# A change to a kernel

A Trainium2 kernel in raw Bass. Each change is traced through the code before it is run; then its result is given, and at the end why.

## The inputs

From the reference program:

~~~python
D_MODEL = 1024
BATCH = 1
SEQ = 128
DEPTH = 2
DEC_BATCH = 1
DEC_SEQ = 256
PAST_LEN = 128
GRID_W = 64
CHUNK = 128
Q_BLOCK = 128
EPS = 1e-6
H_SSD = 8
P_SSD = 64
D_SSD = H_SSD * P_SSD
G_SSD = 2
N_SSD = 64
CONV_W = 5
CONV_DIM = D_SSD + 2 * G_SSD * N_SSD
SSD_PROJ = D_SSD + CONV_DIM + 2 * H_SSD
H_RET = 4
DK_RET = 64
DV_RET = 64
D_RET = H_RET * DV_RET
RET_PROJ = 2 * H_RET * DK_RET + 2 * H_RET * DV_RET
H_MLA = 4
Q_RANK = 256
KV_RANK = 128
NOPE_DIM = 64
ROPE_DIM = 32
V_DIM = 64
D_MLA = H_MLA * V_DIM
MLA_PROJ = Q_RANK + KV_RANK + ROPE_DIM
ROPE_BASE = 10000.0
D_MIX = D_SSD + D_RET + D_MLA
D_IN = SSD_PROJ + RET_PROJ + MLA_PROJ
D_FF = -(-8 * D_MODEL // (3 * 256)) * 256
kernel_name = 'hybrid_ssd_retention_mla_diffusion_step'
~~~

The reference program's inputs, by name, type and shape:

~~~text
x_prompt: float32 [1, 128, 1024]
x_sample: float32 [1, 256, 1024]
c: float32 [1, 1024]
state_ssd: float32 [1, 2, 2, 8, 64, 64]
state_ret: float32 [1, 2, 2, 4, 64, 64]
cache_mla_ckv: float32 [1, 2, 128, 128]
cache_mla_krope: float32 [1, 2, 128, 32]
c_ctx: float32 [1024]
w_ada: float32 [2, 1024, 6144]
b_ada: float32 [2, 6144]
norm1_w: float32 [2, 1024]
w_in: float32 [2, 1024, 2736]
ssd_conv_w: float32 [2, 5, 768]
ssd_conv_b: float32 [2, 768]
ssd_dt_bias: float32 [2, 2, 8]
ssd_A_log: float32 [2, 2, 8]
ssd_D: float32 [2, 8]
ssd_norm_w: float32 [2, 512]
ret_decay_logit: float32 [2, 2, 4]
ret_gn_w: float32 [2, 256]
mla_q_norm_w: float32 [2, 256]
mla_w_uq: float32 [2, 256, 384]
mla_kv_norm_w: float32 [2, 128]
mla_w_ukv: float32 [2, 128, 512]
w_out: float32 [2, 1024, 1024]
norm2_w: float32 [2, 1024]
ffn_w1: float32 [2, 1024, 5632]
ffn_w2: float32 [2, 2816, 1024]
final_norm_w: float32 [1024]
~~~

## The kernel

This version passes the check below. Parts that the changes do not touch are left out, as marked.

~~~python
from contextlib import ExitStack
import numpy as np
import concourse.bass as bass
# ... lines 4 to 9 stand in the diff
P = 128
D = 1024
KD = D // P
DEPTH = 2
CTX, LAT = 128, 256
T = CTX + LAT
NCH = T // P
EPS = 1e-6
HS, HSG, NS = 8, 4, 64
HR, HM = 4, 4
RANKQ, RANKKV, ROPE, NOPE = 256, 128, 32, 64
# ... lines 21 to 27 left out
CS = (0, 132, 260)
# ... lines 29 to 38 left out
def ada_order():
    turns = [(0, 1)]
    for layer in range(DEPTH):
        first = 6 * layer
        turns += [(first + 2,), (first + 3, first + 4)] + [(p,) for p in range(first + 5, min(first + 8, 6 * DEPTH))]
    return [(p, k) for turn in turns for k in range(KD) for p in turn]
assert DEPTH == 2
def columns(*widths):
    return np.concatenate([[0], np.cumsum(widths)]).tolist()
# ... lines 48 to 57 stand in the diff
def program(nc, x_d, const_d, small_d, win_d, wdt_d, wout_d, wf1_d, wf2_d, wada_d, y_d, sssd_d, sret_d, ckv_d, kr_d):
    with ExitStack() as ctx:
        def sb(name, shape, dt=F32, stack=ctx):
            return stack.enter_context(nc.sbuf_tensor(name, shape, dt))
        def sem(name):
            return ctx.enter_context(nc.semaphore(name))
# ... lines 64 to 79 left out
        zeroed = sem("zeroed")
        cond_ready = sem("cond_ready")
        fact1 = sem("fact1")
# ... lines 83 to 88 stand in the diff
        gsq_ready = sem("gsq_ready")
        ms_ready = sem("ms_ready")
        ln_ready = sem("ln_ready")
# ... lines 92 to 99 left out
        v_ready = sem("v_ready")
# ... lines 101 to 106 left out
        cum_ready = sem("cum_ready")
# ... lines 108 to 111 left out
        st_ps = sem("st_ps")
        ssd_state = sem("ssd_state")
        score_ps = sem("score_ps")
        stm_ready = sem("stm_ready")
        row_ps = sem("row_ps")
        ec_ready = sem("ec_ready")
        qsc_ready = sem("qsc_ready")
# ... lines 119 to 125 stand in the diff
        ssd_gated = sem("ssd_gated")
        rexp_ready = sem("rexp_ready")
        rmat_ready = sem("rmat_ready")
        kv_ps = sem("kv_ps")
        kv_ready = sem("kv_ready")
        rvt_ready = sem("rvt_ready")
# ... lines 132 to 179 left out
        small = sb("small", [P, SMALLW])
        const = sb("const", [P, CONSTW])
        cond = sb("cond", [P, KD, CW])
# ... lines 183 to 188 stand in the diff
        with ExitStack() as region:
            hid_hi, hid_lo = (sb(n, [P, KF, T], F32R, region) for n in ("hid_hi", "hid_lo"))
        with ExitStack() as region:
            sq = sb("sq", [P, KD, T], F32, region)
            adaf = sb("adaf", [P, 3, 4, D], F32, region)
        with ExitStack() as region:
            u = sb("u", [P, 16, T], F32, region)
# ... lines 196 to 208 stand in the diff
            att = sb("att", [P, 4, NATT], F32, region)
            ter = sb("ter", [P, 2, HR], F32, region)
            cdr = sb("cdr", [P, 4], F32, region)
# ... lines 212 to 224 stand in the diff
            rq = [upad[:, 2 * d:2 * d + 2, 2:2 + CTX] for d in range(2)]
            kvt, qr = xt, ew[:, :, 0:2, :]
            rp = ew[:, :, 2:4, :]
            vtr = [stm[:, b].rearrange("p g i -> p (g i)") for b in range(2)]
            ry, ry2 = (xt[:].rearrange("p c n -> p (c n)")[:, b * 2 * T:(b + 1) * 2 * T]
                       .rearrange("p (m t) -> p m t", m=2) for b in range(2))
            with ExitStack() as part:
                kh = sb("kh", [P, HM, 512], F32, part)
                sb("attention_gap", [P, 6 * CONVT + NCH * 512 - HM * 512], F32, part)
                ck = sb("ck", [P, 512], F32, part)
                kr = sb("kr", [P, 512], F32, part)
                vm = sb("vm", [P, 4, 256], F32, part)
# ... lines 237 to 242 stand in the diff
            return small[:, k:k + n]
        def spread(ap, n, shape):
            return ap.unsqueeze(len(shape)).to_broadcast([P, *shape[1:], n])
        def over(ap, n):
            return ap.unsqueeze(1).to_broadcast([ap.shape[0], n, ap.shape[1]])
        ident, ones = cc(K_ID), cc(K_ONE)
        tri = (cc(K_U), cc(K_L))
        after = (cc(K_SL), cc(K_SU))
# ... lines 251 to 260 left out
        def _(sp):
            def load_ada(p, k, w=1):
                for half in range(w):
                    b = k * w + half
                    sp.wait_ge(ada_used, p * KD + b + 1)
                    sp.dma_start(adas[:, b % 4, :], wada_d[p * KD + b]).then_inc(ada_in[b % 4], 16)
            def load_w(L, n, j, dst, src):
                sp.wait_ge(w_split, L * NB + n + 1)
                sp.dma_start(dst, src).then_inc(stage_in[j], 16)
            sp.dma_start(const[:], const_d).then_inc(const_in, 16)
            sp.dma_start(x[:], x_d).then_inc(x_in, 16)
            with sp.Fori(0, DEPTH) as L:
                load_w(L, 0, 0, stage[:, 0, 0:P], wdt_d[L])
                load_w(L, 1, 1, stage[:, 1, :], win_d[L * (N_WIN - 1)])
                sp.wait_ge(rstd_ready, L * RSTD + 1)
                sp.dma_start(small[:], small_d[L]).then_inc(small_in, 16)
                for n in range(2, N_WIN):
                    load_w(L, n, n % 2, stage[:, n % 2, :], win_d[L * (N_WIN - 1) + (n - 1)])
# ... lines 279 to 285 stand in the diff
                for k in range(KD):
                    load_ada(L * 6 + 3, k, 2)
                sp.wait_ge(ret_state, L * 4 + 2)
                sp.dma_start(sret_d[L], rout[:].rearrange("p a b c -> p (a b c)")).then_inc(stored, 16)
                sp.wait_ge(ck_ready, L * 3 + 3)
                sp.dma_start(ckv_d[L], ck[:, 0:CTX]).then_inc(stored, 16)
                sp.dma_start(kr_d[L], u[KR0:KR0 + ROPE, U_KR, 0:CTX]).then_inc(stored, 16)
# ... lines 293 to 301 left out
                with sp.Fori(0, 3 - L * 2) as t:
                    i, p, turn = beside_ffn(L, t)
                    load_up(i)
                    sp.wait_ge(rstd_ready, L * RSTD + 7)
# ... lines 306 to 312 left out
            for k in range(0, KD, 2):
                sp.wait_ge(y_ready, k + 2)
                sp.dma_start(y_d[:, k:k + 2, :], sq[:, k:k + 2, :]).then_inc(stored, 16)
            sp.wait_ge(stored, 16 * (4 * DEPTH + KD // 2))
        @block.tensor
        def _(pe):
            mm, tp = nc.tensor.matmul, nc.tensor.transpose
# ... lines 320 to 365 left out
            with pe.Fori(0, DEPTH) as L:
# ... lines 367 to 388 left out
                for c in range(NCH):
                    last = tp(ps[:, 5, c * 16:c * 16 + 16], nt[0:16, 0, c * P:c * P + P], const[0:16, K_ID:K_ID + 16])
                last.then_inc(dt_tr, 1)
                win_block(3)
                pe.wait_ge(loga_ready, L * 2 + 2)
                for d in range(2):
# ... lines 395 to 407 stand in the diff
                    last.then_inc(tr_ps, 1)
                turn_values(0, 6)
                turn_values(1, 7)
                for c in range(NCH):
                    last = tp(ps[:, 5, P + c * P:P + c * P + P], v[:, 4, CS[c]:CS[c] + P], ident)
# ... lines 413 to 415 left out
                win_block(5)
                pe.wait_ge(tr_ready, L * 4 + 4)
# ... lines 418 to 427 stand in the diff
                        rows = slice(g * 64, g * 64 + 64)
                        if q:
                            pe.wait_ge(stm_ready, L * 12 + 2 * q)
                        mm(ps[:, 7, 0:P], v[rows, 4, CS[c]:CS[c] + P], v[rows, 5, CS[c]:CS[c] + P],
                           start=True, stop=True).then_inc(score_ps, 1)
# ... lines 433 to 451 stand in the diff
                                    last = tp(ps[:, 5 + cr, t * P:t * P + P], u[:, U_RK + t, cr * P:cr * P + P], ident)
                                last.then_inc(kv_ps, 1)
                        if q == 0:
# ... lines 455 to 486 stand in the diff
                    for r in range(HR):
                        o = (r % 2) * 64
                        last = mm(ps[o:o + 64, 5 + s % 2, (r // 2) * 64:(r // 2) * 64 + 64],
                                  kvt[:, c, r * 64:r * 64 + 64], vtr[s % 2][:, r * 64:r * 64 + 64], start=True, stop=True)
# ... lines 491 to 496 left out
                for c in range(NCH):
                    if c:
                        pe.wait_ge(rprob_ready, L * 3 + c)
                    for r in range(HR):
                        rows = slice((r % 2) * 64, (r % 2) * 64 + 64)
# ... lines 502 to 512 left out
                    for r in range(HR):
                        rows = slice((r % 2) * 64, (r % 2) * 64 + 64)
# ... lines 515 to 517 left out
                        if c:
                            for d in range(2):
                                if (c, d) in ((1, 0), (2, 1)):
                                    st = small[rows, C_H0R + d * 128 + m * 64:C_H0R + d * 128 + m * 64 + 64]
                                else:
                                    st = hr[rows, d, m, :]
# ... lines 524 to 527 left out
                mm(ps[hrow, 5, 0:LAT], perm, u[hrow, U_KR, CTX:T], start=True, stop=True).then_inc(krot_ps, 1)
# ... lines 529 to 685 left out
        def _(act):
            f = nc.scalar.activation
            def split_hi(L, n, j, width=BLK):
                act.wait_ge(w_used, L * NB + n + 1)
                act.wait_ge(stage_in[j], in_stage(L, n))
                f(whi[:, j, 0:width], stage[:, j, 0:width], ACT.Copy).then_inc(w_hi, 1)
# ... lines 692 to 696 left out
            def split_hi_at(L, i, k, j, width=BLK):
                act.wait_ge(w_used, L * NB + i * 2 + (k + 1))
                act.wait_ge(stage_in[j], in_stage(L, (i, k)))
                f(whi[:, j, 0:width], stage[:, j, 0:width], ACT.Copy).then_inc(w_hi, 1)
            def rstd(val, src, width, inv):
# ... lines 702 to 706 left out
                f(y, y, ACT.Exp, scale=-0.5).then_inc(y0_ready, 1)
            def square(k):
                f(sq[:, k, :], x[:, k, :], ACT.Square).then_inc(sq_ready, 1)
            def modulate(L, half):
                a, b = (8, 0) if half == 0 else (32, 24)
                act.wait_ge(fact1 if half == 0 else fact2, L * 2 + 2)
                for k in range(KD):
                    act.wait_ge(xn_ready, L * 16 + (half * KD + k + 1))
                    for st, t0, t1 in ((1, CTX, T), (0, 0, CTX))[:1 + k % 2]:
                        f(sq[:, k, t0:t1], sq[:, k, t0:t1], ACT.Identity, bias=modl[:, b + k, st:st + 1],
                          scale=modl[:, a + k, st:st + 1]).then_inc(h_whole, 1)
                    act.wait_ge(h_whole, L * 32 + half * 16 + 2 * k + 2)
                    f(h_hi[:, k, :], sq[:, k, :], ACT.Copy).then_inc(h_hi_ready, 1)
                    if half == 1 and k == 3:
                        split_hi(L, N_WIN + 5, 1)
                    if half == 0 and k == 3:
                        act.wait_ge(stage_in[0], in_stage(L, 2))
                        f(whi[:, 0, :], stage[:, 0, :], ACT.Copy).then_inc(w_hi, 1)
            def ffn_tile(L, i, j, width):
                act.wait_ge(w_used, L * NB + i * 2 + (j + N_WIN + N_WOUT + 3))
                act.wait_ge(hid_ready, L * N_F1 + i * 2 + (j + 1))
                f(ny[:, j, :], ps[:, 2 * j, 0:T], ACT.Silu).then_inc(silu_ready, 1)
                split_hi_at(L, i, N_WIN + N_WOUT + j + 2, j, width)
                act.wait_ge(hid_ready, L * N_F1 + i * 2 + (j + 3))
                f(hid_hi[:, bass.ds(i * 2 + j, 1), :], nt[:, j:j + 1, :], ACT.Copy).then_inc(hid_hi_ready, 1)
            def mix_high(L, k, src):
                if k < 6:
                    act.wait_ge(mix_src, L * 6 + k + 1)
                f(h_hi[:, k, :], src, ACT.Copy).then_inc(mix_hi, 1)
# ... lines 736 to 742 left out
            f(cond[:, :, 0:2], cc(K_COND, 2 * KD).rearrange("p (k s) -> p k s", s=2), ACT.Silu).then_inc(cond_ready, 1)
# ... lines 744 to 747 left out
            with act.Fori(0, DEPTH) as L:
                act.wait_ge(w_used, L * NB + 1)
                act.wait_ge(stage_in[0], in_stage(L, 0))
                f(dthi[:], stage[:, 0, 0:P], ACT.Copy).then_inc(w_hi, 1)
# ... lines 752 to 754 left out
                def silu_channels(t):
                    act.wait_ge(conv_ready, L * 6 + t + 1)
                    f(v[:, t, :], v[:, t, :], ACT.Silu, bias=sc(C_CB + t)).then_inc(v_ready, 1)
# ... lines 758 to 773 left out
                f(expa[:], sc(C_ALOG, 16), ACT.Exp).then_inc(exps_ready, 1)
# ... lines 775 to 777 left out
                f(sps[:], spp[:], ACT.Exp, scale=-1.0).then_inc(exps_ready, 1)
                win_out(3)
# ... lines 780 to 789 stand in the diff
                    f(xt[:, c, :], ps[:, 6 + c, :], ACT.Copy).then_inc(tr_ready, 1)
                act.wait_ge(tr_ps, L * 4 + 3)
                f(bt[:].rearrange("p c n -> p (c n)"), ps[:, 5, P:P + T], ACT.Copy).then_inc(tr_ready, 1)
                act.wait_ge(tr_ps, L * 4 + 4)
                f(xt[:, 2, :], ps[:, 0, :], ACT.Copy).then_inc(tr_ready, 1)
                win_out(5)
                for c in range(NCH):
# ... lines 797 to 815 stand in the diff
                                    f(rmt[d][:, r % 2, r // 2, :], cc((K_PF, K_PB)[d]), ACT.Exp,
                                      scale=lg[:, d * HR + r:d * HR + r + 1])
                                for m in range(2):
                                    f(rq[d][:, m, :], cc((K_IP, K_IB)[d]), ACT.Exp,
                                      scale=lg[:, 8 + 2 * m + d:9 + 2 * m + d])
                                f(ter[:, d, :], lg[:, d * HR:d * HR + HR], ACT.Exp, scale=cc(K_PC + d, 1))
                            f(cdr[:], lg[:, 8:12], ACT.Exp, scale=float(P)).then_inc(rexp_ready, 1)
# ... lines 823 to 828 left out
                f(ck[:, P:2 * P], sc(C_CKV, P), ACT.Copy).then_inc(ck_ready, 1)
                f(kr[rrow, 0:CTX], u[rrow, U_KR, 0:CTX], ACT.Copy).then_inc(kr_ready, 1)
                f(kr[rrow, CTX:2 * P], small[rrow, C_KR:C_KR + P], ACT.Copy).then_inc(kr_ready, 1)
# ... lines 832 to 840 left out
                for h in range(HM):
                    act.wait_ge(q_ps, L * HM + h + 1)
                    f(qh[0:96, h, :], ps[0:96, 2 + h % 2, 0:T], ACT.Copy).then_inc(q_taken, 1)
# ... lines 844 to 847 left out
                for h in range(HM):
                    act.wait_ge(k_ps, L * HM + h + 1)
                    f(kh[0:64, h, :], ps[0:64, 2 + h % 2, 0:512], ACT.Copy).then_inc(k_ready, 1)
                for kt in range(4):
                    act.wait_ge(vm_ps, L * 4 + kt + 1)
                    f(vm[:, kt, :], ps[:, 2 if kt % 2 else 7, 0:256], ACT.Copy).then_inc(vm_ready, 1)
                for i in range(NATT + 2):
# ... lines 855 to 861 left out
                    if i >= 2:
# ... lines 863 to 867 left out
                        f(pt[:, a % 2, 0:nk * P], ps[:, 2 + a % 2, 0:nk * P], ACT.Copy).then_inc(pt_ready, 1)
# ... lines 869 to 892 left out
                def down_split(i, m):
                    for j in range(2):
# ... lines 895 to 897 left out
                        f(whi[:, j, 0:F2BLK], stage[:, j, 0:F2BLK], ACT.Copy).then_inc(w_hi, 1)
# ... lines 899 to 917 left out
        def _(dve):
            steps = [0]
            tt, ts, stt = nc.vector.tensor_tensor, nc.vector.tensor_scalar, nc.vector.scalar_tensor_tensor
            def step(L, ins):
                steps[0] += 1
                ins.then_inc(dve_step, 1)
                dve.wait_ge(dve_step, (0 if L is None else L * DVE_STEPS) + steps[0])
# ... lines 925 to 944 left out
            def rstd(L, val, src, width, inv):
# ... lines 946 to 951 left out
                stt(n, t, 1.5, y, ALU.add, ALU.mult).then_inc(rstd_ready, 1)
                dve.wait_ge(rstd_ready, val + 1)
            def normed(L, half):
                def scaled(k):
                    tt(sq[:, k, :], x[:, k, :], nv[:, 0, :], ALU.mult).then_inc(xn_ready, 1)
# ... lines 957 to 959 left out
                for k in range(KD):
                    if k % 2 == 0:
                        dve.wait_ge(xn_ready, L * 16 + (half * KD + k + 1))
                        ts(sq[:, k, 0:CTX], sq[:, k, 0:CTX], modl[:, a + k, 0:1], modl[:, b + k, 0:1], ALU.mult,
                           ALU.add).then_inc(h_whole, 1)
                    if k + 2 < KD:
                        scaled(k + 2)
                    if k == KD - 1:
                        dve.wait_ge(w_split, L * NB + (2 if half == 0 else N_WIN + 5) + 3)
                    dve.wait_ge(h_hi_ready, L * 16 + (half * KD + k + 1))
                    tt(h_lo[:, k, :], sq[:, k, :], h_hi[:, k, :].bitcast(F32), ALU.subtract).then_inc(h_ready, 1)
            def mix_low(L, k, src):
                dve.wait_ge(mix_hi, L * KD + k + 1)
                tt(h_lo[:, k, :], src, h_hi[:, k, :].bitcast(F32), ALU.subtract).then_inc(mix_ready, 1)
# ... lines 974 to 979 left out
            def wout_residual(L, half, m, bank):
                if m % 4 == 3:
                    dve.wait_ge(w_used, L * NB + N_WIN + 2 * half + m // 4 + 3)
                else:
                    dve.wait_ge(wo_ps, L * 12 + half * 6 + m // 4 * 3 + m % 4 + 1)
# ... lines 985 to 995 left out
            dve.sem_inc(x_ready, 1)
            dve.sem_inc(mod_ready, 1)
# ... lines 998 to 1003 stand in the diff
                dve.wait_ge(w_hi, L * NB + 1)
                tt(dtlo[:], stage[:, 0, 0:P], dthi[:].bitcast(F32), ALU.subtract).then_inc(w_split, 1)
# ... lines 1006 to 1028 left out
                nc.vector.tensor_copy(nt[0:16, 0, :], ps[0:16, 0, 0:T]).then_inc(dt_taken, 1)
# ... lines 1030 to 1034 left out
                stt(spp[:], spx[:], -1.0, spx[:], ALU.mult, ALU.max).then_inc(abs_ready, 1)
                dve.wait_ge(exps_ready, L * 2 + 2)
                step(L, ts(spq[:], sps[:], 2.0, None, ALU.add))
                step(L, nc.vector.reciprocal(spq[:], spq[:]))
                step(L, tt(sps[:], sps[:], spq[:], ALU.mult))
                step(L, tt(spq[:], sps[:], sps[:], ALU.mult))
                step(L, ts(spp[:], spq[:], 1.0 / 15, None, ALU.mult))
                for odd in (13, 11, 9, 7, 5, 3):
                    step(L, stt(spp[:], spp[:], 1.0 / odd, spq[:], ALU.add, ALU.mult))
# ... lines 1044 to 1069 stand in the diff
                    dve.wait_ge(y_ps, L * 6 + 2 * c + 2)
                    for m in range(4):
                        vin = v[:, m, CS[c]:CS[c] + P]
                        last = stt(vin, vin, sc(C_DSK + m), ps[:, 4, m * P:m * P + P], ALU.mult, ALU.add)
                    last.then_inc(ssd_y, 1)
                for c in range(NCH):
# ... lines 1076 to 1106 stand in the diff
                            dve.wait_ge(rexp_ready, L + 1)
                            for d in range(2):
                                for o in range(2):
                                    last = stt(rmt[d][:, o], rmt[d][:, o], 0.125, over(tri[d], 2), ALU.mult, ALU.mult)
                            step(L, last)
                            tt(rm, rmt[0], rmt[1], ALU.add).then_inc(rmat_ready, 1)
                            ts(ter[:], ter[:], 0.125, None, ALU.mult).then_inc(rmat_ready, 1)
# ... lines 1114 to 1135 left out
                for c0, t0, t1 in ((0, 0, CTX), (LATC, CTX, T)):
                    z = u[:, U_Z:U_Z + 4, t0:t1]
                    tt(z, z, v[:, 0:4, c0:c0 + t1 - t0], ALU.mult).then_inc(ssd_gated, 1)
# ... lines 1139 to 1144 left out
                for m in range(4):
                    z = u[:, U_Z + m, :]
                    stt(z, z, sc(C_SN + m), nv[:, 0, :], ALU.mult, ALU.mult).then_inc(mix_src, 1)
# ... lines 1148 to 1150 left out
                for m in range(2):
                    q = u[:, U_MQ + m, :]
                    stt(q, q, sc(C_QN + m), nv[:, 0, :], ALU.mult, ALU.mult).then_inc(qn_ready, 1)
# ... lines 1154 to 1164 left out
                tt(ry[:], ry[:], ps[:, 0:2, 0:T], ALU.subtract).then_inc(centred, 1)
# ... lines 1166 to 1170 left out
                tt(kr[rrow, 256:512], kr[rrow, 256:512], rt[rrow, 0, :], ALU.add).then_inc(kr_ready, 1)
                dve.wait_ge(kr_ready, L * 3 + 3)
                nc.vector.tensor_copy(kh[rrow, :, :], over(kr[rrow, :], HM)).then_inc(kh_rope, 1)
                mixer_gates(L)
                for hp in range(2):
# ... lines 1176 to 1181 left out
                    tt(q, q, rt[rrow], ALU.add).then_inc(q_ready, 1)
# ... lines 1183 to 1185 left out
                for i in range(NATT + 1):
                    if i in (1, 2):
                        m = i - 1
                        step(L, stt(ry[:, m, :], ry[:, m, :], sc(C_GN + m), nv[:, m, :], ALU.mult, ALU.mult))
                        tt(ry[:, m, :], ry[:, m, :], u[:, U_G + m, :], ALU.mult).then_inc(mix_src, 1)
# ... lines 1191 to 1194 left out
                    if i < NATT:
# ... lines 1196 to 1198 left out
                        ts(att[:, 1, i:i + 1], att[:, 0, i:i + 1], -SCALE, None, ALU.mult).then_inc(max_ready, 1)
                    if i >= 1:
# ... lines 1201 to 1205 left out
                        ts(w, w, att[:, 3, a:a + 1], None, ALU.mult).then_inc(p_ready, 1)
# ... lines 1207 to 1223 left out
                def ffn_tile(i, j, width):
                    dve.wait_ge(silu_ready, L * N_F1 + i * 2 + (j + 1))
                    tt(nt[:, j, :], ny[:, j, :], ps[:, 2 * j + 1, 0:T], ALU.mult).then_inc(hid_ready, 1)
# ... lines 1227 to 1245 left out
                def ffn_out(i, m, more):
                    for j in range(2):
                        k = 2 * m + j + N_WIN + N_WOUT + N_F1
                        if m == 0 or more:
                            dve.wait_ge(w_hi, L * NB + i * 4 + (k + 3))
                            tt(wlo[:, j, 0:F2BLK], stage[:, j, 0:F2BLK], whi[:, j, 0:F2BLK].bitcast(F32),
                               ALU.subtract).then_inc(w_split, 1)
# ... lines 1253 to 1262 left out
            for k in range(KD):
                stt(sq[:, k, :], x[:, k, :], cc(K_FN + k, 1), nv[:, 0, :], ALU.mult, ALU.mult).then_inc(y_ready, 1)
        @block.gpsimd
        def _(pool):
            g = nc.gpsimd
            dtv = dts[:, 0:48].rearrange("p (c d h) -> p c d h", c=NCH, d=2)
            def split_lo(L, n, j):
                pool.wait_ge(w_split, L * NB + n + 2)
                pool.wait_ge(w_hi, L * NB + n + 1)
                g.tensor_tensor(wlo[:, j, :], stage[:, j, :], whi[:, j, :].bitcast(F32), ALU.subtract)\
                    .then_inc(w_split, 1)
# ... lines 1274 to 1297 stand in the diff
                                    spread(ter[:, d, :], 64, [P, HR]), ALU.mult).then_inc(rvt_ready, 1)
                pool.wait_ge(y_ps, L * 6 + 6)
                for c in range(1, NCH):
# ... lines 1301 to 1306 left out
def constants(b_ada, final_w, conds):
# ... lines 1308 to 1322 left out
    half = ROPE // 2
# ... lines 1324 to 1329 left out
    a[KR0:KR0 + ROPE, K_SIN:K_SIN + LAT] = np.sin(ang)
    for m in range(ROPE):
        if m % half < half // 2:
            a[KR0 + m + half // 2, K_PERM + KR0 + m] = -1.0
        else:
            a[KR0 + m - half // 2, K_PERM + KR0 + m] = 1.0
# ... lines 1336 to 1341 stand in the diff
           w_in, ssd_conv_w, ssd_conv_b, ssd_dt_bias, ssd_A_log, ssd_D, ssd_norm_w, ret_decay_logit, ret_gn_w,
           mla_q_norm_w, mla_w_uq, mla_kv_norm_w, mla_w_ukv, w_out, norm2_w, ffn_w1, ffn_w2, final_norm_w):
    import concourse.bacc as _bacc
    from concourse.bass_utils import run_bass_kernel_spmd as _run
    n = DEPTH
    cat = np.concatenate
    arr = np.asarray
# ... lines 1349 to 1361 left out
        return np.repeat(a, 64, axis=1)
    xt = cat([arr(x_prompt)[0], arr(x_sample)[0]]).T.reshape(KD, P, T).transpose(1, 0, 2)
# ... lines 1364 to 1369 left out
    wdt = blocks(w_in[:, :, 1280:1296], 16).reshape(n, P, P)
    wout = arr(w_out).reshape(n, 2, KW2, P, 2, 4, P).transpose(0, 1, 4, 3, 5, 2, 6).reshape(n * N_WOUT, P, BLK)
    f1 = arr(ffn_w1).reshape(n, D, 2, KF, P).transpose(0, 1, 3, 2, 4).reshape(n, D, 2 * DFF)
    wf1 = blocks(f1, 256).reshape(n * N_F1, P, BLK)
    wf2 = arr(ffn_w2).reshape(n, 2, KH2, P, KD, P).transpose(0, 4, 1, 3, 2, 5).reshape(n * N_F2, P, F2BLK)
    wada = arr(w_ada).reshape(n, KD, P, 6, D).transpose(0, 3, 1, 2, 4).reshape(n * 6 * KD, P, D)
# ... lines 1376 to 1382 stand in the diff
        tiles(ssd_conv_w).transpose(0, 2, 1, 3).reshape(n, P, -1), tiles(ssd_conv_b), tiles(ssd_norm_w),
        tiles(ret_gn_w), tiles(mla_q_norm_w), tiles(mla_kv_norm_w), by_rows(ssd_D),
        everywhere(ssd_dt_bias), everywhere(ssd_A_log), everywhere(ret_decay_logit), by_rows(ret_decay_logit),
        h0s, h0r, arr(cache_mla_ckv)[0].transpose(0, 2, 1), kr,
        arr(mla_w_uq).reshape(n, 2, P, 384).transpose(0, 2, 1, 3).reshape(n, P, 768), arr(mla_w_ukv)], axis=2)
# ... lines 1388 to 1397 left out
    for i, shape in enumerate(OUTS):
        args.append(nc.dram_tensor(f"out_{i}_dram", shape, F32, kind="ExternalOutput").ap())
    program(nc, *args)
# ... lines 1401 to 1407 stand in the diff
            np.ascontiguousarray(krope.transpose(0, 2, 1))[None])
~~~

## The check

Each version is built for the chip and then run in the instruction-level simulator with its race detector on. The run must end, and the outputs must be finite and agree with the reference within bounds. A version can fail by a data race, a semaphore race, a deadlock, NaN or inf, wrong values, a read of memory that it has not written, or a refusal by the build. The simulator fills memory that was never written with NaN and refuses most reads of bytes that still belong to an earlier tile.

## Change 1, to the kernel above

~~~diff
--- before.py
+++ after.py
@@ -4,6 +4,7 @@
 from concourse import mybir
 F32 = mybir.dt.float32
 F32R = mybir.dt.float32r
+BF16 = mybir.dt.bfloat16
 ALU = mybir.AluOpType
 ACT = mybir.ActivationFunctionType
 AX_X = mybir.AxisListType.X
@@ -48,10 +49,11 @@
 (C_N1, C_N2, C_CW, C_CB, C_SN, C_GN, C_QN, C_KN, C_DSK, C_DTB, C_ALOG, C_LGB, C_LGC, C_H0S, C_H0R, C_CKV, C_KR,
  C_UQ, C_UKV, SMALLW) = columns(KD, KD, CONVW * 6, 6, 4, 2, 2, 1, 4, 16, 16, 8, 4, 512, 256, P, P, 768, 512)
 (K_ID, K_U, K_L, K_SU, K_SL, K_BD, K_ONE, K_PF, K_PB, K_IP, K_IB, K_COS, K_SIN, K_PERM, K_PC, K_EPS, K_BADA, K_FN,
- K_COND, CONSTW) = columns(*[P] * 11, LAT, LAT, NOPE + ROPE, 2, 1, DEPTH * 48, KD, 2 * KD)
+ K_COND, K_SEL, CONSTW) = columns(*[P] * 11, LAT, LAT, NOPE + ROPE, 2, 1, DEPTH * 48, KD, 2 * KD, HS)
 U_RQ, U_RK, U_RV, U_MQ, U_CKV, U_KR, U_Z, U_G = 0, 2, 4, 6, 8, 9, 10, 14
 KR0 = NOPE
-DVE_STEPS = 68
+CUMR = (0, 64, 96)
+DVE_STEPS = 74
 RSTD = 6
 ATT = [(c, h) for c in range(NCH) for h in range(HM)]
 NATT = len(ATT)
@@ -83,6 +85,15 @@
         gate2_ready = sem("gate2_ready")
         gate1_ready = sem("gate1_ready")
         hs_decayed = sem("hs_decayed")
+        h0_copied = sem("h0_copied")
+        cumt_ps = sem("cumt_ps")
+        cumt_hi = sem("cumt_hi")
+        cumt_rest = sem("cumt_rest")
+        cumt_ready = sem("cumt_ready")
+        cc_ready = sem("cc_ready")
+        scaled = sem("scaled")
+        amat_ready = sem("amat_ready")
+        sel_ready = sem("sel_ready")
         fact2 = sem("fact2")
         sq_ready = sem("sq_ready")
         sq_used = sem("sq_used")
@@ -119,7 +130,6 @@
         seg_ready = sem("seg_ready")
         e_ready = sem("e_ready")
         prob_ready = sem("prob_ready")
-        vd_ready = sem("vd_ready")
         y_ps = sem("y_ps")
         ssd_y = sem("ssd_y")
         gates_ready = sem("gates_ready")
@@ -183,6 +193,7 @@
         adac = sb("adac", [P, 512])
         mod = sb("mod", [P, DEPTH * 48, 2])
         modl = sb("modl", [P, 48, 2])
+        sel = sb("sel", [P, HS], BF16)
         nv, ny, nt = (sb(n, [P, 2, T]) for n in ("nv", "ny", "nt"))
         upad = sb("upad", [P, 6, PADT])
         ps = ctx.enter_context(nc.psum_tensor("ps", [P, 8, 512], F32))
@@ -196,13 +207,14 @@
             bt = sb("bt", [P, NCH, P], F32, region)
             dts = sb("dts", [P, 60], F32, region)
             spx, spp, sps, spq = (sb(n, [P, 60], F32, region) for n in ("spx", "spp", "sps", "spq"))
-            loga = sb("loga", [P, NCH, 2, HS], F32, region)
+            loga_wide = sb("loga_wide", [P, 80], F32, region)
+            loga = loga_wide[:, 0:48].rearrange("p (c d h) -> p c d h", c=NCH, d=2)
             expa = sb("expa", [P, 16], F32, region)
             lg = sb("lg", [P, 12], F32, region)
             cum = sb("cum", [P, 2, NCH, HS], F32, region)
             tedt = sb("tedt", [P, 2, NCH, HS], F32, region)
-            cd = sb("cd", [P, 2, HSG], F32, region)
-            hs = sb("hs", [P, 2, 256], F32, region)
+            cd = sb("cd", [P, HS], F32, region)
+            late = sb("late", [P, 512], F32, region)[:]
             hr = sb("hr", [P, 2, 2, 64], F32, region)
             sout = sb("sout", [P, 2, 256], F32, region)
             rout = sb("rout", [P, 2, 2, 64], F32, region)
@@ -212,13 +224,15 @@
             with ExitStack() as part:
                 v = sb("v", [P, 6, CONVT], F32, part)
                 xt = sb("xt", [P, NCH, 512], F32, part)
-                vd = sb("vd", [P, 2, 512], F32, part)
+                amat = sb("amat", [P, 2, HSG, P], F32, part)
                 ew = sb("ew", [P, 2, HSG, P], F32, part)
                 stm = sb("stm", [P, 2, 2, P], F32, part)
                 with ExitStack() as edge:
                     ec = sb("ec", [P, 2, HSG, P], F32, edge)
+                    cstack = sb("cstack", [P, 2, LAT], F32, edge)
                 gsq = sb("gsq", [P, 4, T], F32, part)
-                vte = [a[:, d].rearrange("p h i -> p (h i)") for a in (ew,) for d in range(2)] + [vd[:, d] for d in range(2)]
+                cumt = sb("cumt", [P, 2 * T], BF16, part)
+                vte = [a[:, d].rearrange("p h i -> p (h i)") for a in (ew, amat) for d in range(2)]
             lat = slice(LATC + 2, LATC + 2 + LAT)
             rmt = [upad[:, 2 * d:2 * d + 2, lat].rearrange("p o (m i) -> p o m i", m=2) for d in range(2)]
             rm = upad[:, 4:6, lat].rearrange("p o (m i) -> p o m i", m=2)
@@ -237,6 +251,9 @@
                 rt = sb("rt", [P, 2, LAT], F32, part)
                 qh = sb("qh", [P, HM, T], F32, part)
             pr, pt = (adas[:, b, 0:2 * T].rearrange("p (b t) -> p b t", b=2) for b in range(2))
+        enter = (small[:, C_H0S:C_H0S + 512], late)
+        halves = (slice(0, 64), slice(64, P))
+        cum_rows = ps[:, 6:8, :].rearrange("p b t -> p (b t)")[:, 0:2 * T]
         def cc(k, n=P):
             return const[:, k:k + n]
         def sc(k, n=1):
@@ -279,7 +296,7 @@
                     for k in ADA_BESIDE.get(n - 1, ()):
                         load_ada(L * 6 + 2, k)
                     if n == 8:
-                        sp.wait_ge(ssd_state, L * 2 + 1)
+                        sp.wait_ge(ssd_state, L * 3 + 1)
                         sp.dma_start(sssd_d[L], sout[:].rearrange("p a b -> p (a b)")).then_inc(stored, 16)
                 for i in range(2):
                     load_w(L, N_WIN + i, i, stage[:, i, :], wout_d[L * N_WOUT + i])
@@ -395,13 +412,20 @@
                     mm(ps[:, 5, d * 24:d * 24 + 24], tri[d], loga[:, :, d, :], start=True, stop=True)
                     mm(ps[:, 5, 48 + d * 24:72 + d * 24], after[d], loga[:, :, d, :], start=True, stop=True)
                 for c, d in STATE_JOBS[2:]:
-                    for g in range(2):
-                        last = mm(ps[g * 64:g * 64 + 64, 5, 96 + d * 4:100 + d * 4], ones[:, 0:64],
-                                  loga[:, c, d, g * 4:g * 4 + 4], start=True, stop=True)
+                    last = mm(ps[d * 64:d * 64 + 64, 5, 96:96 + HS], ones[:, 0:64], loga[:, c, d, :],
+                              start=True, stop=True)
                 last.then_inc(cum_ps, 1)
+                for c in range(NCH):
+                    for d in range(2):
+                        b, i0 = 6 + c // 2, (c % 2) * 256 + d * P
+                        rows = loga_wide[:, (2 * c + d) * HS:(2 * c + d) * HS + 32]
+                        for r in range(0, P, 32):
+                            last = mm(ps[r:r + 32, b, i0:i0 + P], rows, tri[d], start=True, stop=True)
+                last.then_inc(cumt_ps, 1)
                 win_block(4)
                 pe.wait_ge(v_ready, L * 6 + 6)
                 pe.wait_ge(cum_ready, L * 3 + 3)
+                pe.wait_ge(cumt_rest, L + 1)
                 def turn_values(c, bank):
                     for t in range(4):
                         last = tp(ps[:, bank, t * P:t * P + P], v[:, t, CS[c]:CS[c] + P], ident)
@@ -418,10 +442,12 @@
                 for s, (c, d) in enumerate(STATE_JOBS):
                     pe.wait_ge(vte_ready, L * 4 + s + 1)
                     for g in range(2):
-                        last = mm(ps[g * 64:g * 64 + 64, 6 + s // 2, d * 256:d * 256 + 256],
+                        last = mm(ps[d * 64:d * 64 + 64, 6 + s // 2, g * 256:g * 256 + 256],
                                   bt[:, c, g * 64:g * 64 + 64], vte[s][:, g * 256:g * 256 + 256], start=True, stop=True)
                     last.then_inc(st_ps, 1)
-                pe.wait_ge(ssd_state, L * 2 + 2)
+                pe.wait_ge(ssd_state, L * 3 + 3)
+                pe.wait_ge(cumt_ready, L * 2 + 2)
+                pe.wait_ge(sel_ready, 1)
                 for c in range(NCH):
                     for g in range(2):
                         q = 2 * c + g
@@ -433,19 +459,20 @@
                         if q:
                             pe.wait_ge(seg_ready, L * 6 + q)
                         if q >= 3:
-                            pe.wait_ge(ec_ready, L * 4 + q - 2)
-                        for d in range(2):
-                            for hh in range(HSG):
-                                h = g * HSG + hh
-                                last = mm(ps[:, 5 + d, hh * P:hh * P + P],
-                                          loga[:, c, d, h:h + 1].to_broadcast([P, P]), tri[d], start=True, stop=True)
+                            pe.wait_ge(ec_ready, L * 8 + 2 * (q - 2))
+                        for hh in range(HSG):
+                            h = g * HSG + hh
+                            for d in range(2):
+                                i0 = (2 * c + d) * P
+                                last = mm(ps[:, 5 + d, hh * P:hh * P + P], sel[:, h:h + 1].to_broadcast([P, P]),
+                                          cumt[:, i0:i0 + P], start=True, stop=True)
                         last.then_inc(row_ps, 1)
                         if q == 0:
                             ada_turn(L * TURNS + 1)
                         win_block(6 + q)
                         if q == 5:
                             pe.wait_ge(seg_ready, L * 6 + 6)
-                            pe.wait_ge(ec_ready, L * 4 + 4)
+                            pe.wait_ge(ec_ready, L * 8 + 8)
                             pe.wait_ge(stm_ready, L * 12 + 12)
                             for cr in range(NCH):
                                 for t in range(4):
@@ -455,32 +482,27 @@
                             pe.wait_ge(mod_ready, L * TURNS + 3)
                         if g == 0 and c:
                             pe.wait_ge(ssd_y, L * 3 + c)
-                        pe.wait_ge(vd_ready, L * 6 + 2 * c + 2)
                         if c:
                             pe.wait_ge(qsc_ready, L * 4 + q - 1)
-                        pe.wait_ge(prob_ready, L * 12 + 2 * q + 2)
-                        for hh in range(HSG):
-                            h = g * HSG + hh
-                            o = (h % 2) * 64
-                            out = ps[o:o + 64, 4, (h // 2) * P:(h // 2) * P + P]
-                            for d in range(2):
-                                last = mm(out, vd[:, d, h * 64:h * 64 + 64], ew[:, d, hh, :], start=(d == 0),
-                                          stop=(d == 1 and c == 0))
+                        pe.wait_ge(prob_ready, L * 6 + q + 1)
+                        for pair in range(2):
+                            heads = (2 * pair, 2 * pair + 1)
+                            outs = [ps[o:o + 64, 4, (2 * g + pair) * P:(2 * g + pair) * P + P] for o in (0, 64)]
+                            for hh, out in zip(heads, outs):
+                                h = g * HSG + hh
+                                last = mm(out, xt[:, c, h * 64:h * 64 + 64], ew[:, q % 2, hh, :], start=True, stop=(c == 0))
                             if c:
-                                for d in range(2):
-                                    if (c, d) in ((1, 0), (2, 1)):
-                                        st = small[rows, C_H0S + d * 256 + hh * 64:C_H0S + d * 256 + hh * 64 + 64]
-                                    else:
-                                        st = hs[rows, d, hh * 64:hh * 64 + 64]
-                                    last = mm(out, st, ec[rows, d, hh, :], start=False, stop=(d == 1))
+                                for hh, out in zip(heads, outs):
+                                    s0 = (g * HSG + hh) * 64
+                                    last = mm(out, enter[c - 1][:, s0:s0 + 64], ec[:, g, hh, :], start=False, stop=True)
                         last.then_inc(y_ps, 1)
                 def mean_square(n, tiles):
                     pe.wait_ge(gsq_ready, L * 4 + n)
                     for m, src in enumerate(tiles):
                         last = mm(ps[:, 7, 0:T], ones, src, start=(m == 0), stop=(m == len(tiles) - 1))
                     last.then_inc(ms_ready, 1)
-                pe.wait_ge(kv_ready, L * 3 + 3)
                 for s, (c, d) in enumerate(STATE_JOBS):
+                    pe.wait_ge(kv_ready, L * 3 + c + 1)
                     pe.wait_ge(rvt_ready, L * 4 + s + 1)
                     if s >= 2:
                         pe.wait_ge(ret_state, L * 4 + s - 1)
@@ -780,10 +802,17 @@
                 act.wait_ge(cum_ps, L + 1)
                 f(cum[:].rearrange("p d c h -> p (d c h)"), ps[:, 5, 0:48], ACT.Copy).then_inc(cum_ready, 1)
                 f(tedt[:].rearrange("p d c h -> p (d c h)"), ps[:, 5, 48:96], ACT.Exp).then_inc(cum_ready, 1)
-                f(cd[:].rearrange("p d h -> p (d h)"), ps[:, 5, 96:104], ACT.Exp).then_inc(cum_ready, 1)
+                f(cd[:], ps[:, 5, 96:96 + HS], ACT.Exp).then_inc(cum_ready, 1)
+                act.wait_ge(cumt_ps, L + 1)
+                f(cumt[:], cum_rows, ACT.Copy).then_inc(cumt_hi, 1)
                 for t in range(6):
                     silu_channels(t)
                 use_exp_and_ln()
+                act.wait_ge(v_ready, L * 6 + 6)
+                for g in range(2):
+                    rows = slice(g * 64, g * 64 + 64)
+                    for half in range(2):
+                        f(cstack[half * 64:half * 64 + 64, g, :], v[rows, 5, CS[1]:CS[1] + LAT], ACT.Copy).then_inc(cc_ready, 1)
                 win_out(4)
                 for c in range(2):
                     act.wait_ge(tr_ps, L * 4 + c + 1)
@@ -797,19 +826,23 @@
                     for g in range(2):
                         q = 2 * c + g
                         if c:
-                            rows = slice(g * 64, g * 64 + 64)
                             act.wait_ge(row_ps, L * 6 + q + 1)
                             act.wait_ge(y_ps, L * 6 + q)
-                            f(ec[rows].rearrange("p d h i -> p d (h i)"), ps[rows, 5:7, :], ACT.Exp)\
-                                .then_inc(ec_ready, 1)
+                            for d in range(2):
+                                half = slice(d * 64, d * 64 + 64)
+                                f(ec[half, g].rearrange("p h i -> p (h i)"), ps[half, 5 + d, :], ACT.Exp).then_inc(ec_ready, 1)
                         act.wait_ge(seg_ready, L * 6 + q + 1)
-                        w = ew[:].rearrange("p d h i -> p (d h i)")
+                        w = ew[:, q % 2].rearrange("p h i -> p (h i)")
                         f(w, w, ACT.Exp).then_inc(e_ready, 1)
                         if q == 5:
-                            for cr in range(NCH):
+                            for cr in range(NCH - 1):
                                 act.wait_ge(kv_ps, L * 3 + cr + 1)
                                 f(kvt[:, cr, :], ps[:, 5 + cr, :], ACT.Copy).then_inc(kv_ready, 1)
                         win_out(6 + q)
+                        if q == 5:
+                            act.wait_ge(y_ps, L * 6 + 6)
+                            act.wait_ge(kv_ps, L * 3 + NCH)
+                            f(kvt[:, NCH - 1, :], ps[:, 5 + NCH - 1, :], ACT.Copy).then_inc(kv_ready, 1)
                         if q == 0:
                             for d in range(2):
                                 for r in range(HR):
@@ -998,6 +1031,7 @@
             dve.sem_inc(rstd_ready, 1)
             dve.sem_inc(w_split, 2)
             dve.sem_inc(hid_ready, 2)
+            nc.vector.tensor_copy(sel[:], cc(K_SEL, HS)).then_inc(sel_ready, 1)
             ada_rows(0, 2)
             ada_mod(0, 0, 2)
             with dve.Fori(0, DEPTH) as L:
@@ -1044,26 +1078,38 @@
                 ts(spx[:], spx[:], 0.0, None, ALU.max)
                 step(L, stt(spp[:], spp[:], 1.0, sps[:], ALU.add, ALU.mult))
                 step(L, stt(dts[:], spp[:], 2.0, spx[:], ALU.mult, ALU.add))
-                stt(loga[:].rearrange("p c d h -> p c (d h)"), dts[:, 0:48].rearrange("p (c n) -> p c n", c=NCH), -1.0,
+                nc.vector.memset(loga_wide[:, 48:80], 0.0)
+                stt(loga.rearrange("p c d h -> p c (d h)"), dts[:, 0:48].rearrange("p (c n) -> p c n", c=NCH), -1.0,
                     over(expa[:], NCH), ALU.mult, ALU.mult).then_inc(loga_ready, 1)
                 ts(lg[:], dts[:, 48:60], -1.0, None, ALU.mult).then_inc(loga_ready, 1)
                 conv_pair(2)
                 conv_pair(4)
+                dve.wait_ge(cumt_hi, L + 1)
+                rest = ny[:].rearrange("p a t -> p (a t)")
+                tt(rest, cum_rows, cumt[:], ALU.subtract).then_inc(cumt_rest, 1)
+                dve.wait_ge(cumt_rest, L + 1)
+                low = slice(CUMR[1], P)
+                nc.vector.tensor_copy(cumt[low, :], rest[low]).then_inc(cumt_ready, 1)
+                dve.wait_ge(cumt_ready, L * 2 + 1)
+                low = slice(CUMR[2], P)
+                tt(cumt[low, :], rest[low], cumt[low, :], ALU.subtract).then_inc(cumt_ready, 1)
                 dve.wait_ge(cum_ready, L * 3 + 3)
                 for d in range(2):
                     tt(tedt[:, d], tedt[:, d], dts[:, 0:48].rearrange("p (c d h) -> p d c h", c=NCH, d=2)[:, d],
                        ALU.mult).then_inc(tedt_ready, 1)
                 dve.wait_ge(w_split, L * NB + 5 + 3)
                 split_lo(L, 6, 0)
-                h4 = "p (d h n) -> p (d h) n"
-                tt(hs[:].rearrange("p d (h n) -> p (d h) n", h=HSG), sc(C_H0S, 512).rearrange(h4, d=2, h=HSG),
-                   spread(cd[:].rearrange("p d h -> p (d h)"), 64, [P, 2 * HSG]), ALU.mult).then_inc(hs_decayed, 1)
+                h8 = "p (h n) -> p h n"
+                dve.wait_ge(h0_copied, L + 1)
+                for d, half in enumerate(halves):
+                    tt(enter[1 - d][half].rearrange(h8, h=HS), small[half, C_H0S:C_H0S + 512].rearrange(h8, h=HS),
+                       cd[half].unsqueeze(2).to_broadcast([64, HS, 64]), ALU.mult).then_inc(hs_decayed, 1)
                 dve.wait_ge(st_ps, L * 4 + 2)
                 nc.vector.tensor_copy(sout[:].rearrange("p d n -> p (d n)"), ps[:, 6, :]).then_inc(ssd_state, 1)
                 dve.wait_ge(st_ps, L * 4 + 4)
-                dve.wait_ge(hs_decayed, L + 1)
-                hf = hs[:].rearrange("p d n -> p (d n)")
-                tt(hf, hf, ps[:, 7, :], ALU.add).then_inc(ssd_state, 1)
+                dve.wait_ge(hs_decayed, L * 2 + 2)
+                for d, half in enumerate(halves):
+                    tt(enter[1 - d][half], enter[1 - d][half], ps[half, 7, :], ALU.add).then_inc(ssd_state, 1)
                 split_lo(L, 7, 1)
                 ada_rows(L * 6 + 2)
                 def skip(c):
@@ -1076,31 +1122,34 @@
                     for g in range(2):
                         q = 2 * c + g
                         dve.wait_ge(score_ps, L * 6 + q + 1)
+                        if q >= 2:
+                            dve.wait_ge(amat_ready, L * 6 + q - 1)
                         for d in range(2):
                             tt(stm[:, d, g, :], ps[:, 7, 0:P], tri[d], ALU.mult).then_inc(stm_ready, 1)
                         dve.wait_ge(row_ps, L * 6 + q + 1)
-                        if q:
-                            dve.wait_ge(y_ps, L * 6 + q)
+                        if q >= 2:
+                            dve.wait_ge(y_ps, L * 6 + q - 1)
                         if c:
-                            dve.wait_ge(ec_ready, L * 4 + q - 1)
-                        for d in range(2):
-                            for hh in range(HSG):
-                                h = g * HSG + hh
-                                last = ts(ew[:, d, hh, :], ps[:, 5 + d, hh * P:hh * P + P], cum[:, d, c, h:h + 1], 0.0,
-                                          ALU.subtract, ALU.min)
+                            dve.wait_ge(ec_ready, L * 8 + 2 * (q - 1))
+                        for hh in range(HSG):
+                            h = g * HSG + hh
+                            last = ts(ew[:, q % 2, hh, :], ps[:, 5, hh * P:hh * P + P], cum[:, 0, c, h:h + 1], None, ALU.subtract)
+                        step(L, last)
+                        for hh in range(HSG):
+                            h = g * HSG + hh
+                            last = stt(ew[:, q % 2, hh, :], ps[:, 6, hh * P:hh * P + P], cum[:, 1, c, h:h + 1],
+                                       ew[:, q % 2, hh, :], ALU.subtract, ALU.min)
                         last.then_inc(seg_ready, 1)
                         if q == 0:
                             ada_mod(L * TURNS + 1, L * 6 + 2)
                         if c and g == 0:
                             skip(c - 1)
                         if c:
-                            rows = slice(g * 64, g * 64 + 64)
-                            w = ec[rows].rearrange("p d h i -> p (d h) i")
-                            tt(w, w, over(v[rows, 5, CS[c]:CS[c] + P], 2 * HSG), ALU.mult).then_inc(qsc_ready, 1)
+                            dve.wait_ge(cc_ready, L * 4 + 4)
+                            tt(ec[:, g], ec[:, g], over(cstack[:, g, (c - 1) * P:c * P], HSG), ALU.mult).then_inc(qsc_ready, 1)
                         dve.wait_ge(e_ready, L * 6 + q + 1)
-                        dve.wait_ge(stm_ready, L * 12 + 2 * q + 2)
-                        for d in range(2):
-                            tt(ew[:, d], ew[:, d], over(stm[:, d, g, :], HSG), ALU.mult).then_inc(prob_ready, 1)
+                        dve.wait_ge(amat_ready, L * 6 + q + 1)
+                        tt(ew[:, q % 2], ew[:, q % 2], amat[:, q % 2], ALU.mult).then_inc(prob_ready, 1)
                         if q < 5:
                             split_lo(L, 8 + q, q % 2)
                         if q == 4:
@@ -1274,24 +1323,33 @@
             with pool.Fori(0, DEPTH) as L:
                 for n in (1, 2, 4, 5):
                     split_lo(L, n, n % 2)
+                g.tensor_copy(late, small[:, C_H0S:C_H0S + 512]).then_inc(h0_copied, 1)
                 pool.wait_ge(tedt_ready, L * 2 + 2)
                 pool.wait_ge(tr_ready, L * 4 + 4)
                 h8 = "p (h n) -> p h n"
                 for s, (c, d) in enumerate(STATE_JOBS):
                     g.tensor_tensor(vte[s].rearrange(h8, h=HS), xt[:, c, :].rearrange(h8, h=HS),
                                     spread(tedt[:, d, c, :], 64, [P, HS]), ALU.mult).then_inc(vte_ready, 1)
+                pool.wait_ge(st_ps, L * 4 + 4)
+                back = nt[:].rearrange("p a t -> p (a t)")[:, 0:HSG * P].rearrange("p (h i) -> p h i", h=HSG)
                 for c in range(NCH):
-                    if c == 0:
-                        pool.wait_ge(st_ps, L * 4 + 4)
-                    else:
-                        pool.wait_ge(y_ps, L * 6 + 2 * c)
-                    for d in range(2):
-                        g.tensor_tensor(vd[:, d].rearrange(h8, h=HS), xt[:, c, :].rearrange(h8, h=HS),
-                                        spread(dtv[:, c, d, :], 64, [P, HS]), ALU.mult).then_inc(vd_ready, 1)
+                    for gr in range(2):
+                        q = 2 * c + gr
+                        pool.wait_ge(stm_ready, L * 12 + 2 * q + 2)
+                        if q >= 2:
+                            pool.wait_ge(prob_ready, L * 6 + q - 1)
+                        if q:
+                            pool.wait_ge(amat_ready, L * 6 + q)
+                        for d, out in enumerate((amat[:, q % 2], back)):
+                            g.tensor_tensor(out, over(stm[:, d, gr, :], HSG),
+                                            spread(dtv[:, c, d, gr * HSG:gr * HSG + HSG], P, [P, HSG]), ALU.mult)\
+                                .then_inc(scaled, 1)
+                        pool.wait_ge(scaled, L * 12 + 2 * q + 2)
+                        g.tensor_tensor(amat[:, q % 2], amat[:, q % 2], back, ALU.add).then_inc(amat_ready, 1)
                 pool.wait_ge(rmat_ready, L * 2 + 2)
-                pool.wait_ge(kv_ready, L * 3 + 3)
-                pool.wait_ge(prob_ready, L * 12 + 12)
+                pool.wait_ge(amat_ready, L * 6 + 6)
                 for s, (c, d) in enumerate(STATE_JOBS):
+                    pool.wait_ge(kv_ready, L * 3 + c + 1)
                     if s >= 2:
                         pool.wait_ge(rst_ps, L * 4 + s - 1)
                     g.tensor_tensor(vtr[s % 2].rearrange(h8, h=HR), kvt[:, c, 256:512].rearrange(h8, h=HR),
@@ -1336,6 +1394,8 @@
     a[:, K_BADA:K_BADA + DEPTH * 48] = b_ada
     a[:, K_FN:K_FN + KD] = final_w
     a[:, K_COND:K_COND + 2 * KD] = conds
+    for r in CUMR:
+        a[r:r + HS, K_SEL:K_SEL + HS] = np.eye(HS)
     return a
 OUTS = [(P, KD, T), (DEPTH, P, 512), (DEPTH, P, 256), (DEPTH, P, CTX), (DEPTH, ROPE, CTX)]
 def kernel(x_prompt, x_sample, c, state_ssd, state_ret, cache_mla_ckv, cache_mla_krope, c_ctx, w_ada, b_ada, norm1_w,
@@ -1376,7 +1436,7 @@
     wada = wada[[p * KD + k for p, k in ada_order()]]
     kr = np.zeros((n, P, P), np.float32)
     kr[:, KR0:KR0 + ROPE] = arr(cache_mla_krope)[0].transpose(0, 2, 1)
-    h0s = arr(state_ssd)[0].reshape(n, 2, 2, HSG, 64, 64).transpose(0, 2, 4, 1, 3, 5).reshape(n, P, 512)
+    h0s = arr(state_ssd)[0].transpose(0, 1, 3, 2, 4).reshape(n, P, 512)
     h0r = arr(state_ret)[0].reshape(n, 2, 2, 2, 64, 64).transpose(0, 3, 4, 1, 2, 5).reshape(n, P, 256)
     small = cat([
         tiles(norm1_w), tiles(norm2_w),
@@ -1401,7 +1461,7 @@
     r = _run(nc, [arrays], core_ids=[0]).results[0]
     y, ss, sr, ckv, krope = (r[f"out_{i}_dram"] for i in range(len(OUTS)))
     y = y.transpose(2, 1, 0).reshape(T, D)
-    ss = ss.reshape(n, 2, 64, 2, HSG, 64).transpose(0, 3, 1, 4, 2, 5).reshape(1, n, 2, HS, 64, 64)
+    ss = ss.reshape(n, 2, 64, HS, 64).transpose(0, 1, 3, 2, 4).reshape(1, n, 2, HS, 64, 64)
     sr = sr.reshape(n, 2, 64, 2, 2, 64).transpose(0, 3, 4, 1, 2, 5).reshape(1, n, 2, HR, 64, 64)
     return (np.ascontiguousarray(y[:CTX])[None], np.ascontiguousarray(y[CTX:])[None], np.ascontiguousarray(ss),
             np.ascontiguousarray(sr), np.ascontiguousarray(ckv.transpose(0, 2, 1))[None],
~~~

### Trace

**Step 1. Hunks in order.**
- BF16 name; `K_SEL` (8 columns of `const`); `CUMR`; `DVE_STEPS` 68 to 74.
- Semaphores `h0_copied`, `cumt_*`, `cc_ready`, `scaled`, `amat_ready`, `sel_ready` added; `vd_ready` gone.
- `sel` bf16; `loga` becomes a view of `loga_wide` (80 columns); `cd` [P, 8]; `hs` becomes `late`; `vd` becomes `amat`; `cstack` and `cumt` added; `enter`, `halves`, `cum_rows` (banks 6 and 7).
- SP: the `ssd_state` stride is 3.
- PE: decay into bank 5, cum rows into banks 6/7, state rows by direction, row broadcast through `sel`, paired y matmuls, `kv_ready` wait by chunk.
- ACT: `cumt`, `cstack`, `ec` by half, one `ew` half per q, `kvt` chunk 2 delayed.
- DVE: `sel`, the three-part split, `enter`, the min of two segments, one product.
- Pool: `late`, `amat` through `back` in `nt`, `kv_ready` by chunk.
- Host layouts of `h0s` and `ss`.

**Step 2. Cum rows.** For (c,d), `b = 6 + c//2` and `i0 = (c%2)*256 + d*128`: (0,0) goes to bank 6 column 0, (1,1) to bank 6 column 384, (2,1) to bank 7 column 128. Flat, this is (2c+d)*128, which matches `cumt[:, i0:i0+P]`. The widest weight slice is 40:72 of 80, and `memset(loga_wide[:, 48:80], 0.0)` writes the tail. Each matmul stands alone with `start=True`, so cleared bits cost no data.

**Step 3. Split and selector.** ACT writes the high part to every row. DVE writes rows 64:128 with the rest, then 96:128 with the rest of that. `sel` has ones at 0, 64 and 96 plus h, so the three parts sum to about 24 bits. Both operands of that matmul are bf16. Each dependent pair has a wait (`cumt_hi`, `cumt_rest`, `cumt_ready`). `turn_values(0, 6)` reuses bank 6 after `pe.wait_ge(cumt_rest, L + 1)`. Earlier users of banks 6/7 and the `const_in` wait before the `sel` copy are in left-out lines.

**Step 4. Is one exponential enough?** For j<i the forward segment is at most 0 and the backward one at least 0; for j>i the reverse holds. The min picks the right one. On the diagonal both are near 0 and `amat` carries both dt terms. The mathematics holds.

**Step 5. States.** `enter[0]` is `small`: rows 0:64 raw, rows 64:128 decayed plus bank 7. `enter[1]` is `late`, the opposite. That fits c=1 and c=2 of the old branch. `h0_copied` precedes the in-place write. Pool's read of `small` follows `w_hi` of blocks 4 and 5, which follows `modulate`, whose factors need `small`. Host transposes give (d, N, h, p) both ways. `ssd_state` increments 1+2=3, matching its stride; `hs_decayed` increments 2.

**Step 6. y accumulation.** The heads of a pair sit at partitions 0:64 and 64:128, different quadrants. Both finish their c terms before the next pair's `start=True` clears bits in bank 4. The contraction over 128 rows covers both directions, and `cstack` holds C on both halves. This closes.

**Step 7. Loop waits.** `ec_ready` gives 2 per q from q=2: at q=3 PE waits 2, DVE at q=2 waits 2 and at q=5 waits 8. `ew[q%2]` is rewritten at q=2 after `y_ps` 1 and at q=5 after 4. `stm` at q=2 waits `amat_ready` 1. Pool at q=2 waits `prob_ready` 1 and `amat_ready` 2; `scaled` ends at 12. Six added `step` calls, one per q, make 74. No cycle appears: `amat` q needs only `stm` q and earlier products.

**Step 8. Overlays and space.** `ec` plus `cstack` is 1536 floats, exactly `gsq`; PE's `qsc_ready` wait puts the last `cstack` read before `y_ps` 6. Writers of `gsq` are left out. `ck` and `kr` lie over `amat`, and ACT has now waited `y_ps` 6 before them. `back` needs the transposes out of `nt` finished, which `loga_ready` onwards implies. The u region outgrows the hidden region by a few hundred bytes at most; the full SBUF total cannot be formed from the printed lines.

**Step 9. `kvt` over `xt`.** y now reads `xt[:, c]` directly. ACT at q=5 has waited `y_ps` 5, so chunks 0 and 1 of `xt` are free. Chunk 2 is copied after `y_ps` 6. PE reaches that count with `prob_ready` 6, which needs only `e_ready` 6, issued earlier by ACT. The SBUF side is ordered.

**Step 10. The PSUM side of the same change.** At q=5 PE transposes chunk cr into bank `5 + cr`: chunk 0 in bank 5, chunk 1 in bank 6, chunk 2 in bank 7. ACT copies them with `kv_ready` 1, 2, 3. The retention jobs write `ps[o:o + 64, 5 + s % 2, ...]`. The first two jobs are the context ones, both c=0: `sout` is taken from jobs 0 and 1 for the prompt state, and jobs 2 and 3 are the latent chunks.
- s=0: bank 5, wait `kv_ready` 1. Bank 5 was read by the chunk 0 copy. Ordered.
- s=1: bank 6, wait `kv_ready` L*3+1 again. Bank 6 is read by ACT's chunk 1 copy, whose completion gives `kv_ready` L*3+2.
- s=2: bank 5, after `kv_ready` 2. s=3: bank 6, after 3.

The old line `pe.wait_ge(kv_ready, L * 3 + 3)` covered every bank; the new wait counts chunks of data, not banks.

**Step 11. Can another wait order s=1 behind the chunk 1 copy?** Between the transposes and job 1, PE waits on `qsc_ready`, `prob_ready` 6, `kv_ready` L*3+1 and `rvt_ready` L*4+2. `prob_ready` 6 implies `e_ready` 6, which ACT issues before any `kvt` copy. `rvt_ready` 2 comes from Pool, which waits `rmat_ready` (DVE, no kv wait), `amat_ready` 6 and `kv_ready` L*3+1 for both c=0 jobs. `y_ps` is PE's own. ACT's `win_out(11)` follows the chunk 0 and chunk 1 copies, but no printed PE wait before job 1 needs it. So PE's write to bank 6 columns 0:128, all partitions, has no edge from ACT's read of bank 6 columns 0:512. By time the two Pool multiplies probably cover that copy, but time is not an order. The Trainium skill's PSUM page asks for a semaphore guard per bank × quadrant, and a TensorE write against a ScalarE read there is a collision.

**Step 12. Weighing.** Arithmetic, layouts and loop counts hold. The one unclosed pair is ACT's read of `ps[:, 6, :]` for `kvt[:, 1]` against retention job 1's write of bank 6. A detector that follows semaphore edges should report it in layer 0. Smaller risks are the tight SBUF total and the unseen users of banks 6/7. The forecast is a data race on bank 6.

Verdict before the run: it fails with a data race (chance of passing: 24 in 100).

### Result

The version failed with a data race.

~~~text
PsumBankConflict: PSUM bank conflict (core 0): PE WRITE(ps) and the earlier Activation READ(ps) both use PSUM bank 6, partitions 0-31, and nothing orders them: the earlier instruction is Activation instruction #113 and engine PE is only synchronized with Activation instructions through #112.
Prior Instruction I-3629 : ACT Activation wait:S[kv_ps]>=R[Activation_tmp_3626] out=[dt.float32@xt_set+512:[[1536, 128], [1, 512]]] in=[dt.float32@ps_set+3072:[[4096, 128], [1, 512]], 0, 1, 0] func=ActivationFunctionType.Copy  update:S[kv_ready]++1
Current Instruction I-1777 :  PE Matmult wait:S[rvt_ready]>=R[PE_tmp_1255] out=[dt.float32@ps_set+3072:[[4096, 64], [1, 64]]] in=[dt.float32@stm_set+256:[[512, 128], [1, 64]], dt.float32@xt_set:[[1536, 128], [1, 64]]] start_tensor_calc=True stop_tensor_calc=True tile_size=(128, 64) tile_position=(0, 0) 
~~~

## Trying a fix

Steps 10 and 11 found this. The PE write is retention job `s=1` into bank 6; Activation #113 is the chunk 1 `kvt` copy that brings `kv_ready` to `L * 3 + 2`, while PE is synchronized only through #112. The PE wait must count the copy that empties each job's bank.

~~~diff
--- before.py
+++ after.py
@@ -503,5 +503,5 @@
                     last.then_inc(ms_ready, 1)
                 for s, (c, d) in enumerate(STATE_JOBS):
-                    pe.wait_ge(kv_ready, L * 3 + c + 1)
+                    pe.wait_ge(kv_ready, L * 3 + max(c, s % 2) + 1)
                     pe.wait_ge(rvt_ready, L * 4 + s + 1)
                     if s >= 2:
~~~

Job 1 now waits for count 2, which follows the read of bank 6; the other jobs keep their counts. No deadlock arises: ACT issues that copy before `win_out(11)`, and PE has already made its transposes. The last chunk's wait still covers bank 7 before `mean_square`. The remaining risk is a later fault hidden by this one, likely in left-out users of `nt`, `ny` or the overlays, or in the values. Chance of passing: 76 in 100.

The patched version passed the check.

The run confirms that waiting for the copy that frees bank 6 closes the reported pair, and no second fault showed; the patched version was not run on a chip. The patch cures the fault and keeps the per-chunk wait: only job 1's overlap with the chunk 1 copy goes, and that overlap was the fault. That "the other jobs keep their counts", and that bank 7 is covered, rest on the left-out `STATE_JOBS`.

## Why change 1 failed

Here the PSUM write must be ordered after the earlier read that another engine makes of the same bank and quadrants, whichever chunk the matmul reads. Before the change `pe.wait_ge(kv_ready, L * 3 + 3)` covered all three banks.

The Trainium skill's PSUM page says that a TensorE write overlapping a ScalarE read in one bank × quadrant raises an error and the read mostly returns wrong data, so a chip is harmed if the two overlap in time (not run).

The trace in hindsight. The forecast was right, and by the true cause. Step 10 decided it, noting that the wait "counts chunks of data, not banks"; step 11 then showed that neither `rvt_ready` nor `prob_ready` orders job 1 behind the chunk 1 copy.

The order of `STATE_JOBS` in step 10, with s=2 and s=3, rests on a left-out definition, though the message confirms c=0 for job 1. Step 11 kept to printed PE waits, and the message settles that none supplied the edge. Step 9's "needs only `e_ready` 6" leaves out `amat_ready` 6, for which the DVE product also waits; Pool gives that count before its first `kv_ready` wait, so the order found there stands. Step 12's "in layer 0" fits the message's Activation #113. The doubts of steps 8 and 12 about space and earlier users of banks 6/7 are settled for the simulator by the patched version, which changes one wait.

To carry over. When a wait for all of several copies is narrowed to a per-chunk count, check the bank that each consumer writes as well as the chunk it reads: that count, or another edge, must also put the write after the other engines' earlier reads of that PSUM bank in the quadrants written.
